# Closing semaphore wait, clear and reset moved from the Activation queue to the TensorE queue in a raw-semaphore interleave kernel

A Trainium2 kernel in Tile, reviewed for correctness before it was run.

## The reference

~~~python
import numpy as np
def setup_inputs():
    batch, seq, dim = 32, 256, 1024
    return {
        "x": np.random.randn(batch, seq, dim).astype(np.float32),
        "y": np.random.randn(batch, seq, dim).astype(np.float32),
    }
def reference(x: np.ndarray, y: np.ndarray) -> np.ndarray:
    batch, seq, dim = x.shape
    result = np.zeros((batch, seq, dim * 2), dtype=np.float32)
    result[..., 0::2] = x
    result[..., 1::2] = y
    return result.astype(np.float32)
import numpy as _np_drawn
_drawn = setup_inputs
def setup_inputs():
    _np_drawn.random.seed(255864058)
    return _drawn()
~~~

## The kernel before

This version passed the check below.

~~~python
import concourse.bass as bass
import concourse.tile as tile
from concourse import mybir
def _interleave(nc, x, y, out):
    P = 128
    W = 8192
    H = W // 2
    total = 1
    for s in x.shape:
        total *= s
    n = total // (P * W)
    assert n * P * W == total
    def rows(ap, names, k):
        flat = ap.rearrange("b s d -> (b s d)")
        return flat[k * names : (k + 1) * names].rearrange("(p w) -> p w", p=P)
    fp32 = mybir.dt.float32
    xt = [nc.alloc_sbuf_tensor(f"xt{b}", [P, W], fp32).ap() for b in (0, 1)]
    yt = [nc.alloc_sbuf_tensor(f"yt{b}", [P, W], fp32).ap() for b in (0, 1)]
    ot = [nc.alloc_sbuf_tensor(f"ot{b}", [P, W], fp32).ap() for b in (0, 1)]
    xsem = [nc.alloc_semaphore(f"xsem{b}") for b in (0, 1)]
    hsem = nc.alloc_semaphore("hsem")
    ysem = [nc.alloc_semaphore(f"ysem{b}") for b in (0, 1)]
    woven = nc.alloc_semaphore("woven")
    osem = [nc.alloc_semaphore(f"osem{b}") for b in (0, 1)]
    xs = [rows(x, P * W, k) for k in range(n)]
    ys = [rows(y, P * W, k) for k in range(n)]
    os_ = [rows(out, 2 * P * W, k) for k in range(n)]
    nc.sync.dma_start(out=xt[0][:, :H], in_=xs[0][:, :H]).then_inc(xsem[0], 16)
    nc.scalar.dma_start(out=xt[0][:, H:], in_=xs[0][:, H:]).then_inc(hsem, 16)
    for k in range(n):
        b = k % 2
        if k >= 2:
            nc.sync.wait_ge(woven, 4 * (k - 2) + 3)
        if k:
            nc.sync.dma_start(out=xt[b], in_=xs[k]).then_inc(xsem[b], 16)
        if k >= 2:
            nc.sync.wait_ge(woven, 4 * (k - 2) + 4)
        nc.sync.dma_start(out=yt[b], in_=ys[k]).then_inc(ysem[b], 16)
    for k in range(n):
        b = k % 2
        for h in (0, 1):
            c = slice(h * H, (h + 1) * H)
            if h == 0:
                nc.vector.wait_ge(xsem[b], 16 * (k // 2 + 1))
            elif k == 0:
                nc.vector.wait_ge(hsem, 16)
            if k:
                nc.vector.wait_ge(osem[h], 16 * k)
            nc.vector.tensor_copy(out=ot[h][:, 0::2], in_=xt[b][:, c]).then_inc(woven, 1)
            if h == 0:
                nc.vector.wait_ge(ysem[b], 16 * (k // 2 + 1))
            nc.vector.tensor_copy(out=ot[h][:, 1::2], in_=yt[b][:, c]).then_inc(woven, 1)
    for k in range(n):
        for h in (0, 1):
            nc.scalar.wait_ge(woven, 4 * k + 2 * h + 2)
            nc.scalar.dma_start(
                out=os_[k][:, h * W : (h + 1) * W], in_=ot[h]
            ).then_inc(osem[h], 16)
    nc.scalar.wait_ge(osem[0], 16 * n)
    used = sorted(s.num for s in [*xsem, hsem, *ysem, woven, osem[0]])
    assert used == list(range(used[0], used[-1] + 1)), used
    nc.scalar.sem_clear(range(used[0], used[-1] + 1))
    nc.scalar.nop(nofuse=True).wait_op(osem[1], 16 * n, "sem-ge").then_inc(
        osem[1], -16 * n
    )
def kernel_body(tc, x, y, out):
    nc = tc.nc
    tc.close()
    tc.compile()
    _interleave(nc, x, y, out)
    blocks = nc.main_func.blocks
    for engine in (mybir.EngineType.SP, mybir.EngineType.Activation):
        opening = blocks[0].instructions
        at, moved = next(
            (b, i)
            for b in blocks[1:]
            for i in b.instructions
            if i.engine == engine and i.opcode == "DMACopy"
        )
        assert not (moved.sync_info and moved.sync_info.on_wait)
        body = at.instructions
        body.remove(moved)
        gate = next(
            n
            for n, i in enumerate(opening)
            if i.engine == engine and i.opcode == "Drain"
        )
        opening.insert(gate, moved)
        at.instructions = body
        blocks[0].instructions = opening
_INS = ['x', 'y']
_OUTS = [((32, 256, 2048), 'float32')]
def kernel(**inputs):
    import numpy as _np
    import concourse.bacc as _bacc
    import concourse.tile as _tile
    from concourse import mybir as _mybir
    from concourse.bass_utils import run_bass_kernel_spmd as _run
    nc = _bacc.Bacc("TRN2", target_bir_lowering=False, num_devices=1)
    arrays, args = {}, []
    for name in _INS:
        a = _np.ascontiguousarray(inputs[name])
        if a.dtype.kind in "iu":
            a = a.astype(_np.int64)
        arrays[f"in_{name}_dram"] = a
        args.append(nc.dram_tensor(f"in_{name}_dram", a.shape, _mybir.dt.from_np(a.dtype), kind="ExternalInput").ap())
    for i, (shape, dtype) in enumerate(_OUTS):
        dt = _mybir.dt.from_np(_np.dtype(dtype))
        args.append(nc.dram_tensor(f"out_{i}_dram", shape, dt, kind="ExternalOutput").ap())
    with _tile.TileContext(nc) as tc:
        kernel_body(tc, *args)
    r = _run(nc, [arrays], core_ids=[0])
    got = tuple(r.results[0][f"out_{i}_dram"] for i in range(len(_OUTS)))
    return got[0]
~~~

## The change

The kernel interleaves x and y by loading 4 MiB blocks, weaving them on VectorE into two output halves, and storing each half from the Activation queue. The change moves the closing work (the wait for the first output half, the range clear of the semaphores, and the final reset of `osem[1]`) to TensorE, which is otherwise idle. The Activation queue is then left with only its waits and its DMA issues. All semaphores should still be zero when the kernel ends.

~~~diff
--- before.py
+++ after.py
@@ -55,13 +55,13 @@
             nc.scalar.wait_ge(woven, 4 * k + 2 * h + 2)
             nc.scalar.dma_start(
                 out=os_[k][:, h * W : (h + 1) * W], in_=ot[h]
             ).then_inc(osem[h], 16)
-    nc.scalar.wait_ge(osem[0], 16 * n)
+    nc.tensor.wait_ge(osem[0], 16 * n)
     used = sorted(s.num for s in [*xsem, hsem, *ysem, woven, osem[0]])
     assert used == list(range(used[0], used[-1] + 1)), used
-    nc.scalar.sem_clear(range(used[0], used[-1] + 1))
-    nc.scalar.nop(nofuse=True).wait_op(osem[1], 16 * n, "sem-ge").then_inc(
+    nc.tensor.sem_clear(range(used[0], used[-1] + 1))
+    nc.tensor.nop(nofuse=True).wait_op(osem[1], 16 * n, "sem-ge").then_inc(
         osem[1], -16 * n
     )
 def kernel_body(tc, x, y, out):
     nc = tc.nc
~~~

## The check

The check is the build for the chip, then a run in the instruction-level simulator with its race detector on. The run must end, and the outputs must be finite and agree with the reference within bounds. The ways it can end:

A. it passes
B. a data race: two accesses to the same memory (SBUF, PSUM or DRAM) that nothing orders, a PSUM bank conflict among them
C. a semaphore race: a wait that different increments can meet, or an increment or clear that is not ordered with a wait and can change what the wait sees
D. deadlock or hang: instructions wait on each other for ever, whether the build finds the cycle, the simulator stops, or the run times out
E. NaN or inf turns up in an output or on the way
F. wrong values: finite, but they differ from the reference by more than the check allows
G. a read of memory that was never written or still holds another tile's data, or an access out of bounds
H. the build refuses the kernel: no space, an operand or instruction that the hardware rules do not allow, or a check of the builder such as low-precision accumulation
I. the chip stops the program with an error

## The review, before the run

**Sizes.** The total is 32·256·1024 = 8388608 elements and `P * W` is 1048576, so `n` = 8. Six `[128, 8192]` fp32 tensors take 192 KiB per partition, which fits and is unchanged. The indices of `ot[h][:, 0::2]`, `xt[b][:, c]` and `os_[k][:, h * W : (h + 1) * W]` are unchanged. There is no PSUM and no arithmetic, so values and NaN are not a concern of this edit.

**Data buffers.**
- `xt` and `yt` refills wait for `woven` at 4(k-2)+3 and 4(k-2)+4. These follow the last x copy and the last y copy of block k-2.
- `ot[h]` is rewritten only after `osem[h]` reaches 16·k.
- The stores wait for `woven` at 4k+2h+2.
- None of this moved, and it passed before.

**The opening move in `kernel_body`.** It takes the first SP and the first Activation `DMACopy`. Both still exist and carry no wait.

**The clear, one semaphore at a time.** TensorE now runs `nc.tensor.wait_ge(osem[0], 16 * n)` and then clears `xsem`, `hsem`, `ysem`, `woven` and `osem[0]`. Reaching `osem[0]` = 128 proves that store (7,0) has landed. That store was issued after Activation saw `woven` >= 4·7+0+2 = 30. TensorE has no other wait before the clear, so it knows nothing later than that.

- `xsem`, `ysem`, `hsem`: VectorE's last waits on them come at or before k=7, h=0, ahead of increment 30. All their increments were needed by those waits. Ordered.
- `osem[0]`: VectorE's last wait is for 112 at k=7, h=0, also before increment 30. The eight stores make up the 128 that TensorE waits for. Ordered.
- SP's waits on `woven`: the largest is 4·5+4 = 24 at k=7. It precedes the last y load, which VectorE waits for before increment 30. Ordered.
- `woven`, increments 31 and 32: VectorE makes them with the two k=7, h=1 copies. Before them it waits for `osem[1]` >= 112 and nothing from TensorE. Neither is implied by `osem[0]` = 128. Not ordered with the clear.
- `woven`, Activation's last wait: `nc.scalar.wait_ge(woven, 4 * k + 2 * h + 2)` with k=7, h=1 asks for 32. Nothing orders this wait before TensorE's clear.

In the old version the clear sat behind that same wait in the Activation queue. Program order therefore placed it after the wait for 32, and so after all 32 increments. Moving it to another queue drops that edge, and no semaphore replaces it.

**What it could do at run time.** If the clear lands before Activation has passed its wait for 32, `woven` restarts from zero and can reach at most 2. Store (7,1) is then never issued, and TensorE's nop waits for ever for `osem[1]` = 128. Increments arriving after the clear would also leave `woven` non-zero.

The likely timing hides this. Store (7,0) moves 4 MiB, about 10 to 12 µs. The two h=1 copies of 4096 fp32 elements take about 4.3 µs each at one element per cycle, or about half that in a two-port mode. They can start once store (6,1), queued earlier, is complete. Activation would normally pass its wait before the clear, so an actual hang is unlikely. That is a margin of time and not an ordering, and the race detector looks for the ordering.

**The final nop.** `osem[1]` = 128 needs store (7,1), issued after `woven` = 32, which follows VectorE's last wait for `osem[1]` >= 112. Subtracting 128 there is ordered. Had the range clear come after that wait, it would have been safe too.

**Build.** The contiguity assert on `used` is unchanged. Waits, clears and nops are sequencer work, so TensorE should accept them. The remaining build risk is small.

The place that deserves least trust is `nc.tensor.sem_clear(...)` including `woven`, against Activation's wait for 32 and VectorE's last two increments.

A 6%, B 2%, C 83%, D 6%, E 0%, F 1%, G 0%, H 1%, I 1%.

Forecast: C.

## The result

The version failed with a semaphore race.

~~~text
SemaphoreRace: PE (I-208) clears semaphore 105:woven from 32 to 0 but is not ordered after these increments of it, which may then land after it:
  DVE (I-173) (incremented it to 31)
  DVE (I-174) (incremented it to 32)
~~~

## The repair

A later version passed the same check. Against the failing version:

~~~diff
--- before.py
+++ after.py
@@ -56,10 +56,10 @@
             nc.scalar.dma_start(
                 out=os_[k][:, h * W : (h + 1) * W], in_=ot[h]
             ).then_inc(osem[h], 16)
-    nc.tensor.wait_ge(osem[0], 16 * n)
+    nc.scalar.wait_ge(osem[0], 16 * n)
     used = sorted(s.num for s in [*xsem, hsem, *ysem, woven, osem[0]])
     assert used == list(range(used[0], used[-1] + 1)), used
-    nc.tensor.sem_clear(range(used[0], used[-1] + 1))
+    nc.scalar.sem_clear(range(used[0], used[-1] + 1))
     nc.tensor.nop(nofuse=True).wait_op(osem[1], 16 * n, "sem-ge").then_inc(
         osem[1], -16 * n
     )
~~~

## Why

**The fault.** Of the three statements the edit moved from the Activation queue to the TensorE queue, two make the fault:

- `nc.tensor.wait_ge(osem[0], 16 * n)`
- `nc.tensor.sem_clear(range(used[0], used[-1] + 1))`

The cleared range includes `woven`. Before the clear, TensorE waits for nothing except `osem[0]`.

**What that wait proves.** With `n` = 8 the wait asks for 128, so all eight h=0 stores have landed. The last of them was issued after Activation passed `nc.scalar.wait_ge(woven, 4 * k + 2 * h + 2)` with k=7, h=0, which asks for 4·7+0+2 = 30. TensorE therefore knows of 30 increments of `woven`.

VectorE makes 4·8 = 32 increments in all. The last two come from the k=7, h=1 copies, which raise `woven` to 31 and to 32. Before them VectorE waits for `osem[1]` at 16·7 = 112. That wait has no link to TensorE's clear in either direction.

**The message.** The detector names exactly these two: I-173 "incremented it to 31" and I-174 "incremented it to 32". It also says the clear took `woven` "from 32 to 0". In this run, then, both increments had already arrived when the clear executed. The message reports no bad value; it concerns an ordering that only timing supplied.

**What the version before the change had.** Activation ran the wait for 32 (k=7, h=1) and later the clear, in one queue. Program order put the clear after that wait, and so after all 32 increments. Moving the clear to another queue dropped this edge, and nothing replaced it.

**The repair.** Both the `osem[0]` wait and the `sem_clear` return to `nc.scalar`.

- The `sem_clear` line removes the reported fault. The clear again follows Activation's own wait for `woven` >= 32.
- The `wait_ge` line must move with it because `osem[0]` is in the cleared range. If the wait had stayed on TensorE, the clear on Activation would have had no order after the last `osem[0]` increments. That half-repair was not run.

This is a cure and does not merely silence the check: every increment of `woven`, and Activation's last wait on it, now precede the clear through a wait and queue order.

**What stayed.** The closing `nc.tensor.nop(nofuse=True).wait_op(osem[1], 16 * n, "sem-ge")` remains on TensorE in the version that passed, so using TensorE for closing work was not the fault. That nop touches only `osem[1]`, which is not in `used`. It waits for the full 128 itself. Reaching 128 needs store (7,1), which was issued after `woven` = 32 and so after VectorE's last wait on `osem[1]`.

**What the evidence does not settle.** The message lists increments only. Activation's wait for 32 was equally unordered with the clear by the code, but no run shows whether the detector would report that separately. Adding a TensorE wait for `osem[1]` at 128 before the clear should also restore the order, since that count implies `woven` reached 32; not run.

## On a chip

It could do harm: if the clear landed while `woven` was at 30 or 31, Activation's wait for 32 could never be met, store (7,1) would not be issued, and TensorE's nop would wait for ever. This rests on the code and on the Trainium skill's "Trainium Architecture — The Big Picture", which says the engines run in parallel and synchronize only through semaphores. No chip run is shown, and in the simulated run `woven` was already at 32 when the clear ran.

## The review in hindsight

The review was right in both cause and letter. The deciding step was to ask what TensorE knows at the clear: "TensorE has no other wait before the clear, so it knows nothing later than that." It then took each cleared semaphore in turn against the count of 30 and found that only `woven` was left over, with "increments 31 and 32", the same two the tool names.

It also kept timing apart from ordering. It judged a hang unlikely because of the long store, and still chose the semaphore race. The "from 32 to 0" in the message agrees with that.

Its remark that the clear would have been safe after the `osem[1]` wait has no run behind it, but it follows from the code.

## What to carry to other kernels

When a semaphore clear moves to another engine's queue, list every wait that stood before it in the old queue, because each was an ordering edge that the move can drop. For each semaphore in the cleared range, find all its increments and the last wait on each engine that waits for it, and check that the waits and queue order ahead of the clear on the clearing engine imply them all. A run in which the count is already full at the clear does not show that the clear is ordered. Check that the waits that guard the clear stand ahead of it in the new queue, without taking away a wait that the old queue still needs (here the wait for 32 also guards store (7,1)); a copied wait does not by itself order another engine's wait on the same semaphore before the clear.
